# A change to a kernel

A Trainium2 kernel in Tile. Each change is traced through the code before it is run; then its result is given, and at the end why.

## The inputs

From the reference program:

~~~python
D_MODEL = 2048
BATCH = 1
SEQ = 256
DEPTH = 1
DEC_BATCH = 8
DEC_SEQ = 1
PAST_LEN = 1024
PAGE_SIZE = 128
MEM_LEN = 256
CHUNK = 128
G_GROUPS = 8
G_WIDTH = 768
G_GDIM = G_WIDTH // G_GROUPS
SWA_HEADS = 12
SWA_KV = 4
SWA_HD = 64
SWA_WIDTH = SWA_HEADS * SWA_HD
SWA_KV_WIDTH = SWA_KV * SWA_HD
WINDOW = 128
QBLOCK = 128
MEM_HEADS = 4
MEM_HD = 128
MEM_WIDTH = MEM_HEADS * MEM_HD
N_BRANCH = 3
D_FF = 5632
CONV_W = 3
EPS = 1e-6
N_IN = 2 * G_WIDTH + SWA_WIDTH + 2 * SWA_KV_WIDTH + MEM_WIDTH + N_BRANCH * D_MODEL
kernel_name = 'hybrid_gmlp_swa_mem_convffn_step'
_drawn_inputs = setup_inputs
def setup_inputs(seed: int = 0) -> dict:
    key = jax.random.key(seed)
    ks = jax.random.split(key, 32)
    def nrm(k, shape, scale):
        return jax.random.normal(k, shape, jnp.float32) * scale
    win_buf = min(WINDOW, PAST_LEN)
    return {
        'x_prompt': nrm(ks[0], (BATCH, SEQ, D_MODEL), 1.0),
        'x_sample': nrm(ks[1], (DEC_BATCH, DEC_SEQ, D_MODEL), 1.0),
        'cache_swa_k': nrm(ks[2], (DEPTH, DEC_BATCH, win_buf, SWA_KV, SWA_HD), 1.0),
        'cache_swa_v': nrm(ks[3], (DEPTH, DEC_BATCH, win_buf, SWA_KV, SWA_HD), 1.0),
        'cache_mem_k': nrm(ks[4], (DEPTH, DEC_BATCH, MEM_LEN, MEM_HEADS, MEM_HD), 1.0),
        'cache_mem_v': nrm(ks[5], (DEPTH, DEC_BATCH, MEM_LEN, MEM_HEADS, MEM_HD), 1.0),
        'state_conv': nrm(ks[6], (DEPTH, DEC_BATCH, CONV_W - 1, 2 * D_FF), 1.0),
        'mem_prompt': nrm(ks[7], (BATCH, MEM_LEN, D_MODEL), 1.0),
        'norm_mix_g': 1.0 + nrm(ks[8], (DEPTH, D_MODEL), 0.02),
        'w_in': nrm(ks[9], (DEPTH, D_MODEL, N_IN), D_MODEL ** -0.5),
        'gmlp_norm_g': 1.0 + nrm(ks[10], (DEPTH, G_WIDTH), 0.02),
        'gmlp_ws': nrm(ks[11], (DEPTH, G_GROUPS, CHUNK, CHUNK), 0.5 * CHUNK ** -0.5),
        'gmlp_bs': 1.0 + nrm(ks[12], (DEPTH, G_GROUPS, CHUNK), 0.02),
        'attn_sinks': nrm(ks[13], (DEPTH, SWA_HEADS), 0.5),
        'mem_norm_g': 1.0 + nrm(ks[14], (DEPTH, D_MODEL), 0.02),
        'w_mem_kv': nrm(ks[15], (DEPTH, D_MODEL, 2 * MEM_WIDTH), D_MODEL ** -0.5),
        'w_br_g': nrm(ks[16], (DEPTH, G_WIDTH, D_MODEL), G_WIDTH ** -0.5),
        'w_br_a': nrm(ks[17], (DEPTH, SWA_WIDTH, D_MODEL), SWA_WIDTH ** -0.5),
        'w_br_m': nrm(ks[18], (DEPTH, MEM_WIDTH, D_MODEL), MEM_WIDTH ** -0.5),
        'w_out': nrm(ks[19], (DEPTH, D_MODEL, D_MODEL), D_MODEL ** -0.5),
        'norm_ffn_g': 1.0 + nrm(ks[20], (DEPTH, D_MODEL), 0.02),
        'w_up': nrm(ks[21], (DEPTH, D_MODEL, 2 * D_FF), D_MODEL ** -0.5),
        'conv_w': nrm(ks[22], (DEPTH, CONV_W, 2 * D_FF), CONV_W ** -0.5),
        'conv_b': nrm(ks[23], (DEPTH, 2 * D_FF), 0.02),
        'w_down': nrm(ks[24], (DEPTH, D_FF, D_MODEL), D_FF ** -0.5),
        'final_norm_g': 1.0 + nrm(ks[25], (D_MODEL,), 0.02),
    }
def setup_inputs(seed=0):
    import zlib
    import numpy as np
    out = dict(_drawn_inputs(seed))
    spreads = {}
    factors = {'norm_mix_g': 2.766,
     'gmlp_norm_g': 21.27,
     'gmlp_bs': 21.907,
     'attn_sinks': 49.456,
     'mem_norm_g': 21.352,
     'norm_ffn_g': 8.039,
     'conv_b': 10.993,
     'final_norm_g': 20.107,
     'cache_mem_k': 5.028,
     'cache_mem_v': 4.705}
    for name, (base, spread) in spreads.items():
        noise = np.random.default_rng([zlib.crc32(name.encode()), seed]).standard_normal(out[name].shape)
        drawn = base * np.exp(spread * noise) if base else spread * noise
        out[name] = jnp.asarray(drawn.astype(out[name].dtype))
    for name, factor in factors.items():
        out[name] = (out[name] * factor).astype(out[name].dtype)
    return out
~~~

## The kernel

This version passes the check below. Parts that the changes do not touch are left out, as marked.

~~~python
import math
from contextlib import ExitStack
import concourse.bass as bass
import concourse.tile as tile
from concourse import mybir
from concourse.masks import make_identity
from concourse._compat import with_exitstack
F32 = mybir.dt.float32
F32R = mybir.dt.float32r
BF16 = mybir.dt.bfloat16
AF = mybir.ActivationFunctionType
ALU = mybir.AluOpType
AX = mybir.AxisListType
PSUM = bass.MemoryType.PSUM
D = 2048
NP = 256
NS = 8
NT = NP + NS
KB = D // 128
FF = 5632
FB = FF // 128
EPS = 1e-6
# ... lines 23 to 30 left out
class InOrder:
    def __init__(self, tc, eng):
        self.tc, self.eng, self.prev = tc, eng, None
    def __getattr__(self, name):
        f = getattr(self.eng, name)
        def call(*a, **k):
            r = f(*a, **k)
            if self.prev is not None:
# ... lines 39 to 45 left out
def body(ctx, tc, x_prompt, x_sample, cache_swa_k, cache_swa_v, cache_mem_k, cache_mem_v, state_conv,
         mem_prompt, norm_mix_g, w_in, gmlp_norm_g, gmlp_ws, gmlp_bs, attn_sinks, mem_norm_g, w_mem_kv,
         w_br_g, w_br_a, w_br_m, w_out, norm_ffn_g, w_up, conv_w, conv_b, w_down, final_norm_g,
         slope_col,
         y_prompt, y_sample, o_kp, o_vp, o_ks, o_vs, o_mk, o_mv, o_gp, o_gs, o_cp, o_cs):
    nc = tc.nc
    V, S, T, Y, G = (InOrder(tc, e) for e in (nc.vector, nc.scalar, nc.tensor, nc.sync, nc.gpsimd))
    add_, mul_, sub_ = ALU.add, ALU.mult, ALU.subtract
    cst = ctx.enter_context(tc.tile_pool(name="cst", bufs=1))
    res = ctx.enter_context(tc.tile_pool(name="res", bufs=1))
    wp = ctx.enter_context(tc.tile_pool(name="wp", bufs=3))
    sm = ctx.enter_context(tc.tile_pool(name="sm", bufs=4))
    psA = ctx.enter_context(tc.tile_pool(name="psA", bufs=4, space=PSUM))
    psM = ctx.enter_context(tc.tile_pool(name="psM", bufs=4, space=PSUM))
    def acc_t(name="acc"):
        return psA.tile([128, 512], F32, name=name, tag="acc")
    def mis_t(name="mis"):
        return psM.tile([128, 512], F32, name=name, tag="mis")
    TL = {}
    clock = [0]
    def at(slot, fn):
        assert slot > clock[0], (slot, clock[0])
        TL.setdefault(slot, []).append(fn)
    def later(n, fn):
        at(clock[0] + n, fn)
    def pump():
        clock[0] += 1
        for fn in TL.pop(clock[0], ()):
            fn()
    def drain():
        while TL:
            pump()
    def inv_sqrt(dst, v, shape):
        y = sm.tile(shape, F32, name="rs_y", tag="rs_y%d" % shape[1], bufs=2)
        t = sm.tile(shape, F32, name="rs_t", tag="rs_t%d" % shape[1], bufs=2)
        def a():
            S.activation(y, v, AF.Sqrt)
        def b():
            V.reciprocal(y, y)
            V.scalar_tensor_tensor(out=t, in0=y, scalar=-0.5, in1=y, op0=mul_, op1=mul_)
# ... lines 86 to 126 stand in the diff
    xhi = res.tile([128, KB, NT], F32R, name="xhi", tag="xhi")
    xlo = res.tile([128, KB, NT], F32R, name="xlo", tag="xlo")
    gT = cst.tile([128, 64], F32, name="gT")
    cvT = cst.tile([128, 4, 88], F32, name="cvT")
    r_bc = cst.tile([128, NT], F32, name="r_bc")
# ... lines 132 to 192 stand in the diff
    def gains():
        tp = mis_t("gtp")
        T.transpose(out=tp[:, 0:48], in_=grow, identity=ident[:48, :48])
        V.tensor_copy(gT[:, 16:64], tp[:, 0:48])
# ... lines 197 to 203 stand in the diff
        los = [wp.tile([128, 512], F32R, name="wlo", tag="wlo", bufs=6) for _ in range(2)]
        vs = []
        for j in range(2):
            v = (raw[:, j, :n], his[j][:, :n], los[j][:, :n])
            if pairs:
                v = (v[0].rearrange("p (h i d) -> p h i d", h=2, i=3),) + tuple(
                    x.rearrange("p (i h d) -> p h i d", h=2, i=3) for x in v[1:])
            vs.append(v)
        for r, h, l in vs:
# ... lines 213 to 218 stand in the diff
        ws, nxt, pos = {}, 0, 0
        for i, (sp, fn) in enumerate(items):
            if sp is None:
                fn()
                continue
# ... lines 224 to 237 stand in the diff
            fn(ws.pop(i))
# ... lines 239 to 245 stand in the diff
                if pre:
                    pre(kc)
# ... lines 248 to 261 stand in the diff
                        mid(kc)
                    pump()
            return mm
        for kc in range(nkb // 2):
            items.append(((lambda raw, kc=kc: load(raw, kc), 128 * nm, pairs), chunk(kc)))
    def wload(w, c0, n, r0=0):
        def load(raw, kc):
            a = r0 + 256 * kc
            Y.dma_start(raw[:, :, :n], w[a:a + 256, c0:c0 + n].rearrange("(j p) n -> p j n", p=128))
        return load
    def r_evac(name, b0, f=None):
        def evac(m, ps):
            if f is None:
                V.tensor_tensor(R[name][:, b0 + m, :], ps, r_bc, op=mul_)
            else:
                V.scalar_tensor_tensor(out=R[name][:, b0 + m, :], in0=ps, scalar=f, in1=r_bc, op0=mul_, op1=mul_)
        return evac
    win = w_in[0]
    def xab():
        return xhi, xlo
    def f6(name, dt=F32):
        R[name] = R["mix"].tile([128, 6, NT], dt, name=name, tag="f6", bufs=5)
        return R[name]
# ... lines 285 to 294 stand in the diff
        pb = st_pb.enter_context(tc.tile_pool(name="pb", bufs=1))
        R["kvT"] = pb.tile([128, 4, NT], F32, name="kvT")
        R["mkT"] = pb.tile([128, 4, 256], F32, name="mkT")
        R["mv_tm"] = pb.tile([128, 2, 512], F32, name="mv_tm")
        f6("qT")
# ... lines 300 to 316 stand in the diff
    gemm(wload(win, 2304, 512), KB, 4, xab, r_evac("kvT", 0))
    act(lambda: plan())
    def mem_load(i):
        if i < 4:
            ml = M["ml", i] = R["me"].tile([128, 2, 512], F32, name="ml", tag="ml", bufs=2)
            Y.dma_start(ml, mem_prompt[0, :, 512 * i:512 * i + 512].rearrange("(t p) f -> p t f", p=128))
    def mem_prep(kc):
        me = R["me"]
        ml = M["ml", kc // 2][:, :, 256 * (kc % 2):256 * (kc % 2) + 256]
        tp = mis_t("mtp")
        for j in range(2):
            for tb in range(2):
                c = 256 * j + 128 * tb
                T.transpose(out=tp[:, c:c + 128], in_=ml[:, tb, 128 * j:128 * j + 128], identity=ident)
        mhi = me.tile([128, 2, 256], F32R, name="mhi", bufs=2)
        mlo = me.tile([128, 2, 256], F32R, name="mlo", bufs=2)
        g = [gT[:, 16 + 2 * kc + j:17 + 2 * kc + j] for j in range(2)]
        for j in range(2):
            S.activation(mhi[:, j, :], tp[:, 256 * j:256 * j + 256], AF.Copy, scale=g[j])
        for j in range(2):
            V.scalar_tensor_tensor(out=mlo[:, j, :], in0=tp[:, 256 * j:256 * j + 256], scalar=g[j], in1=mhi[:, j, :],
                                   op0=mul_, op1=sub_)
        junk = me.tile([128, 256], BF16, name="junk", bufs=1)
        for tb in range(2):
            S.activation(junk, ml[:, tb, :], AF.Square, accum_out=ssm[:, tb, kc:kc + 1])
        M[kc] = (mhi, mlo)
        if kc % 2:
            later(13, lambda: mem_load(kc // 2 + 2))
    def pre_m(kc):
        if kc == 0:
            f4("qmT")
            R["me"] = st_me.enter_context(tc.tile_pool(name="me", bufs=1, side="right"))
            mem_load(0)
            mem_load(1)
        if kc == 6:
            mem_prep(0)
    gemm(wload(win, 2816, 512), KB, 4, xab, r_evac("qmT", 0, MS), pre=pre_m)
    def mem_norm():
        vm = sm.tile([128, 2], F32, name="vm", bufs=1)
        def a():
            V.reduce_sum(vm, ssm, axis=AX.X)
            V.tensor_scalar(vm, vm, 1.0 / D, EPS, op0=mul_, op1=add_)
            M["n"] = inv_sqrt(rmm, vm, [128, 2])
            M["n"][0]()
        later(3, a)
        later(6, lambda: M["n"][1]())
    def mem_out(c):
        for tb in range(2):
            tr = slice(128 * tb, 128 * tb + 128)
            a = M["acc"][2 * c + tb]
# ... lines 367 to 372 left out
            else:
                S.activation(t, a, AF.Copy, scale=rmm[:, tb:tb + 1])
# ... lines 375 to 379 left out
    def mk_trans(tb):
        tp = mis_t("mktp")
        mk = M["mk", tb]
        for h in range(4):
            T.transpose(out=tp[:, 128 * h:128 * h + 128], in_=mk[:, 128 * h:128 * h + 128], identity=ident)
        later(2, lambda: S.copy(R["mkT"][:, :, 128 * tb:128 * tb + 128], tp.rearrange("p (h t) -> p h t", h=4)))
    def mem_chunk(kc, c):
        def mm(ws):
            if kc == 0 and c == 0:
                M["acc"] = [acc_t("macc") for _ in range(4)]
# ... lines 390 to 394 left out
            for j in range(2):
                hi, lo = ws[j]
                first, last = kc == 0 and j == 0, kc == 7 and j == 1
                for tb in range(2):
                    a = slice(128 * tb, 128 * tb + 128)
                    o = M["acc"][2 * c + tb]
                    T.matmul(o, lhsT=mhi[:, j, a], rhs=hi, start=first, stop=False)
                    T.matmul(o, lhsT=mhi[:, j, a], rhs=lo, start=False, stop=False)
                    T.matmul(o, lhsT=mlo[:, j, a], rhs=hi, start=False, stop=last)
# ... lines 404 to 407 left out
    for kc in range(8):
        for c in range(2):
            items.append(((lambda raw, kc=kc, c=c: wload(w_mem_kv[0], 512 * c, 512)(raw, kc), 512, False),
# ... lines 411 to 415 left out
    for c in range(2):
        gemm(wload(win, 384 * c, 384), KB, 3, xab, r_evac("uT", 3 * c))
    for c in range(2):
        gemm(wload(win, 768 + 384 * c, 384), KB, 3, xab, r_evac("vT", 3 * c))
# ... lines 420 to 432 left out
    def mem_closed():
        st_me.close()
        f4("om_hi", F32R)
        f4("om_lo", F32R)
    def conv_plan(p, b):
        sv = state_conv[0].rearrange("b r (n q i) -> q (b r) n i", q=4, i=32)
        st = {}
        def opening():
            s5 = st["p"] = st_s5.enter_context(tc.tile_pool(name="s5", bufs=1))
            st["crow"] = []
            for c in range(4):
                crow = s5.tile([88, 128], F32, name="crow", bufs=4)
                Y.dma_start(crow, (conv_w[0, c] if c < 3 else conv_b[0]).rearrange("(k p) -> k p", p=128))
                st["crow"].append(crow)
            for c in range(2):
                load(c)
        def load(c):
# ... lines 450 to 453 left out
        def taps_(i):
            tp = mis_t("ctp")
            T.transpose(out=tp[:, 0:88], in_=st["crow"][i], identity=ident[:88, :88])
            later(1, lambda: V.tensor_copy(cvT[:, i, :], tp[:, 0:88]))
        def rows(c, k):
            ns = slice(22 * c + 11 * k, 22 * c + 11 * k + 11)
# ... lines 460 to 464 left out
            def w(i):
                return cvT[:, i, ns].unsqueeze(2).to_broadcast([128, 11, 8])
            def one():
                G.tensor_tensor(P8[:, ns, :], sr[:, :, :, 0], w(0), op=mul_)
                G.tensor_tensor(t1, sr[:, :, :, 1], w(1), op=mul_)
                G.tensor_tensor(P8[:, ns, :], P8[:, ns, :], t1, op=add_)
                if k and c < 2:
                    load(c + 2)
# ... lines 473 to 476 left out
        for c in range(4):
            for k in range(2):
                p(b + 20 + 5 * k + (10 * c if c < 2 else 10 * c + 6), rows, c, k)
        p(b + 65, st_s5.close)
    def swa_plan(p, b):
        st, A, B = {}, {}, {}
        def opening():
            s2 = st["c"] = st_s2.enter_context(tc.tile_pool(name="s2", bufs=1))
            sp = st["p"] = st_s2p.enter_context(tc.tile_pool(name="s2p", bufs=1))
# ... lines 486 to 499 left out
            Y.dma_start(st["sinkb"], attn_sinks[0].partition_broadcast(128))
            Y.dma_start(st["slc"], slope_col)
            for bb in range(4):
                Y.dma_start(st["sinkc"][32 * bb:32 * bb + 12, :], attn_sinks[0].rearrange("(h o) -> h o", o=1))
        def kv_tokens():
            kvT = R["kvT"]
            tp, tp2 = mis_t("vtp"), mis_t("ktp")
            for tb in range(2):
                for q in range(2):
                    c = 128 * (2 * tb + q)
                    T.transpose(out=tp[:, c:c + 128], in_=kvT[:, 2 + q, 128 * tb:128 * tb + 128], identity=ident)
            for q in range(2):
                T.transpose(out=tp2[:, 128 * q:128 * q + 128], in_=kvT[:, q, 128:256], identity=ident)
            def cp():
                S.copy(st["vv_tm"], tp.rearrange("p (a b) -> p a b", a=2))
                S.copy(st["k_tm"], tp2[:, 0:256])
            later(1, cp)
        def kv_tokens_s():
            tp = mis_t("kstp")
            for c in range(4):
                T.transpose(out=tp[:8, 128 * c:128 * c + 128], in_=R["kvT"][:, c, 256:264], identity=ident)
# ... lines 521 to 539 left out
        def biased(t):
# ... lines 541 to 545 left out
            nm = A["nm", t] = sm.tile([128, 2], F32, name="nm")
# ... lines 547 to 549 left out
        def expd(t):
            q, half, i = heads[t]
            h = 6 * q + 3 * half + i
            s, nm = A["s", t], A.pop(("nm", t))
# ... lines 554 to 615 left out
        def load(n, src, b):
# ... lines 617 to 634 left out
        def s_bias(k):
            sS = B["sS", k] = st["s"].tile([128, 129], F32, name="sS", tag="sS", bufs=2)
            V.scalar_tensor_tensor(out=sS, in0=st["Ds"], scalar=st["slc"], in1=B["ps"][:, 0:129], op0=mul_, op1=add_)
            nm = B["nm", k] = sm.tile([128, 1], F32, name="nm1")
            V.reduce_max(nm, sS, axis=AX.X)
            V.tensor_scalar(nm, nm, st["sinkc"], -1.0, op0=ALU.max, op1=mul_)
        def s_exp(k):
            sS, nm = B["sS", k], B["nm", k]
# ... lines 643 to 680 left out
        def s_out(lo):
            for q in range(2):
                for half in range(2):
                    pr = slice(64 * half, 64 * half + 64)
                    o = st["nv"][pr, q].rearrange("p b i -> p i b")[:, 3 * half:3 * half + 3, :]
                    hi = R["oa_hi"][pr, 3 * q:3 * q + 3, 256:264]
# ... lines 687 to 713 left out
    def mem_plan(p):
        A, st = {}, {}
# ... lines 716 to 745 left out
        def s_max():
            nm = A["nm"] = sm.tile([32, 1], F32, name="nm3", bufs=1)
# ... lines 748 to 756 left out
        def s_back():
            tp = A["st2"] = mis_t("stt2")
            for jb in range(2):
                T.transpose(out=tp[:, 32 * jb:32 * jb + 32], in_=A["pS"][:, 128 * jb:128 * jb + 128],
                            identity=ident[:32, :32])
# ... lines 762 to 810 left out
        def maxed(h):
            nm = A["nm", h] = sm.tile([128, 2], F32, name="nm2", bufs=2)
            V.reduce_max(nm, A["ps", h].rearrange("p (a b) -> p a b", a=2), axis=AX.X)
            V.tensor_scalar(nm, nm, -1.0, None, op0=mul_)
        def expd(h):
            p_ = A["p", h] = st["v"].tile([128, 2, 256], F32, name="p_", tag="p_", bufs=2)
            den = A["d", h] = sm.tile([128, 2], F32, name="den2", bufs=2)
            ps, nm = A.pop(("ps", h)), A["nm", h]
# ... lines 819 to 872 left out
    def gmlp_plan(p, b):
        st, A = {}, {}
# ... lines 875 to 885 left out
        def loads():
            for c in range(2):
                Y.dma_start(st["wr", c], gmlp_ws[0, 4 * c:4 * c + 4].rearrange("g t s -> t g s"))
            Y.dma_start(st["bsr"], gmlp_bs[0])
            Y.dma_start(st["gbc"], gmlp_norm_g[0].partition_broadcast(128))
            Y.dma_start(st["w00"], gmlp_ws[0, :, 0, 0].partition_broadcast(8))
            Y.dma_start(st["b00"], gmlp_bs[0, :, 0].partition_broadcast(8))
# ... lines 893 to 897 left out
        def w_trans(c):
            tp = A["w", c] = mis_t("wtp")
            for g in range(4):
                T.transpose(out=tp[:, 128 * g:128 * g + 128], in_=st["wr", c][:, g, :], identity=ident)
        def w_copy(c):
            S.copy(st["wT"][:, 4 * c:4 * c + 4, :], A.pop(("w", c)).rearrange("p (g t) -> p g t", g=4))
        def b_trans():
            tp = A["b"] = mis_t("bstp")
            T.transpose(out=tp[:, 0:8], in_=st["bsr"], identity=ident[:8, :8])
        def b_copy():
            V.tensor_copy(st["bsT"], A.pop("b")[:, 0:8])
        def rows(tb):
            return (128, st["vg"][:, tb, :]) if tb < 2 else (8, st["vs"])
        def v_trans(tb, i):
            n, _ = rows(tb)
            tp = A["v", tb, i] = mis_t("vgtp")
            for k in range(4 - 2 * i):
                T.transpose(out=tp[:n, 128 * k:128 * k + 128], in_=R["vT"][:, 4 * i + k, 128 * tb:128 * tb + n],
                            identity=ident)
        def v_copy(tb, i):
            n, d = rows(tb)
            c = 512 - 256 * i
            V.tensor_copy(d[:, 512 * i:512 * i + c], A.pop(("v", tb, i))[:n, 0:c])
        def v_sq(tb):
            n, d = rows(tb)
            j = st["p"].tile([128, 768], BF16, name="gj")
            S.activation(j[:n], d, AF.Square, accum_out=st["ss"][:n, tb:tb + 1])
        def v_var():
            V.tensor_scalar(st["ss"], st["ss"], 1.0 / 768, EPS, op0=mul_, op1=add_)
            A["n"] = inv_sqrt(st["rv"], st["ss"], [128, 3])
            A["n"][0]()
        def v_norm(tb):
            n, d = rows(tb)
            V.scalar_tensor_tensor(out=d, in0=d, scalar=st["rv"][:n, tb:tb + 1], in1=st["gbc"][:n], op0=mul_, op1=mul_)
        def v_store():
            G.dma_start(o_gp[0, 0], st["vg"][:, 1, :])
            G.dma_start(o_gs[0, :, 0, :], st["vs"])
        def mix(gp):
            ps = A["m", gp] = mis_t("mps")
# ... lines 937 to 940 left out
        def mix_out(gp):
            ps = A.pop(("m", gp))
            for g in range(2):
                gg = 2 * gp + g
                V.tensor_scalar(st["vg"][:, :, 96 * gg:96 * gg + 96],
                                ps[:, 192 * g:192 * g + 192].rearrange("p (t c) -> p t c", t=2),
                                st["bsT"][:, gg:gg + 1], None, op0=add_)
        def m_trans(bp):
            tp = A["t", bp] = mis_t("mtp_")
            for k in range(2):
                for tb in range(2):
                    f = 128 * (2 * bp + k)
                    T.transpose(out=tp[:, 256 * k + 128 * tb:256 * k + 128 * tb + 128], in_=st["vg"][:, tb, f:f + 128],
                                identity=ident)
        def m_mul(bp):
            u = R["uT"][:, 2 * bp:2 * bp + 2, 0:256]
            V.tensor_tensor(u, A.pop(("t", bp)).rearrange("p (b t) -> p b t", b=2), u, op=mul_)
        def s_mix():
            v = st["vs"].rearrange("p (g c) -> p g c", g=8)
            V.tensor_tensor(v, v, st["w00"].unsqueeze(2).to_broadcast([8, 8, 96]), op=mul_)
            V.tensor_tensor(v, v, st["b00"].unsqueeze(2).to_broadcast([8, 8, 96]), op=add_)
        def s_trans():
            tp = A["s"] = mis_t("astp")
            for k in range(6):
                T.transpose(out=tp[:, 8 * k:8 * k + 8], in_=st["vs"][:, 128 * k:128 * k + 128], identity=ident[:8, :8])
        def s_mul():
            V.tensor_tensor(R["uT"][:, :, 256:264], A.pop("s")[:, 0:48].rearrange("p (b t) -> p b t", b=6),
# ... lines 968 to 970 left out
        def o_hi(i):
            k = slice(2 * i, 2 * i + 2)
            S.copy(R["og_hi"][:, k, :], R["uT"][:, k, :])
        def o_lo(i):
            k = slice(2 * i, 2 * i + 2)
            V.tensor_tensor(R["og_lo"][:, k, :], R["uT"][:, k, :], R["og_hi"][:, k, :], op=sub_)
# ... lines 977 to 986 left out
        for tb in range(3):
# ... lines 988 to 993 left out
        for tb in range(3):
# ... lines 995 to 1008 left out
        p(b + 61, st_s1.close)
    def gates(gi):
        for br in range(3):
            def pre(kc, br=br):
                if kc == 0:
                    R["gt", gi, br] = R["gtp%d" % (gi % 2)].tile([128, 4, NT], F32, name="gt", tag="gt")
            def evac(m, ps, br=br):
                gt = R["gt", gi, br]
                V.tensor_tensor(gt[:, m, :], ps, r_bc, op=mul_)
                if m % 2:
                    later(2, lambda: S.activation(gt[:, m - 1:m + 1, :], gt[:, m - 1:m + 1, :], AF.Sigmoid))
            gemm(wload(win, 3328 + D * br + 512 * gi, 512), KB, 4, xab, evac, pre=pre)
    def wload_a(c0):
        def load(raw, kc):
            for j in range(2):
                q, i = (2 * kc + j) // 3, (2 * kc + j) % 3
                for half in range(2):
                    a = 64 * (6 * q + 3 * half + i)
                    Y.dma_start(raw[64 * half:64 * half + 64, j, :], w_br_a[0, a:a + 64, c0:c0 + 512])
        return load
    def open_gt():
        R["gtp1"] = st_gt.enter_context(tc.tile_pool(name="gtp1", bufs=3, side="right"))
    def open_merge():
        drain()
        st_pb.close()
        mg = st_mg.enter_context(tc.tile_pool(name="mg", bufs=1))
        R["m"] = (mg.tile([128, KB, NT], F32R, name="mghi"), mg.tile([128, KB, NT], F32R, name="mglo"))
# ... lines 1036 to 1039 left out
    def branch(gi):
        c0 = 512 * gi
        for br, (ld_, nk, nm) in enumerate(((wload(w_br_g[0], c0, 512), 6, "og"), (wload_a(c0), 6, "oa"),
                                            (wload(w_br_m[0], c0, 512), 4, "om"))):
            def evac(m, ps, br=br):
                g0, gt = R["gt", gi, 0], R["gt", gi, br]
                V.tensor_tensor(gt[:, m, :], ps, gt[:, m, :], op=mul_)
                if br:
                    later(2, lambda: V.tensor_tensor(g0[:, m, :], g0[:, m, :], gt[:, m, :], op=add_))
                if br == 2:
                    hi, lo = (x[:, 4 * gi + m, :] for x in R["m"])
                    later(3, lambda: S.copy(hi, g0[:, m, :]))
                    later(5, lambda: V.tensor_tensor(lo, g0[:, m, :], hi, op=sub_))
            gemm(ld_, nk, 4, lambda nm=nm: (R[nm + "_hi"], R[nm + "_lo"]), evac)
    branch(0)
    gates(2)
    branch(1)
    gates(3)
    branch(2)
    branch(3)
    def square(kb):
        if kb == 0:
            S.activation(ssum, xT[:, kb, :], AF.Square)
            return ssum
        sq = sm.tile([128, NT], F32, name="sq", tag="sq", bufs=4)
        S.activation(sq, xT[:, kb, :], AF.Square)
        return sq
    def open_xg():
        R["xg"] = (res.tile([128, KB, NT], F32R, name="xg_hi", tag="xhi"),
                   res.tile([128, KB, NT], F32R, name="xg_lo", tag="xlo"))
    act(open_xg)
    def out_evac(gi):
        def evac(m, ps):
            kb = 4 * gi + m
            x = xT[:, kb, :]
            hi, lo = (t[:, kb, :] for t in R["xg"])
            g = gT[:, 32 + kb:33 + kb]
            V.tensor_tensor(x, ps, x, op=add_)
            def one():
                S.activation(hi, x, AF.Copy, scale=g)
                sq = square(kb)
                if kb:
                    later(2, lambda: G.tensor_tensor(ssum, ssum, sq, op=add_))
                later(2, lambda: V.scalar_tensor_tensor(out=lo, in0=x, scalar=g, in1=hi, op0=mul_, op1=sub_))
            later(1, one)
        return evac
# ... lines 1086 to 1095 stand in the diff
        st_mix.close()
        ff = R["ff"] = ctx.enter_context(tc.tile_pool(name="ff", bufs=1))
        R["a"] = (ff.tile([128, 24, NT], F32R, name="ahi"), ff.tile([128, 24, NT], F32R, name="alo"))
        R["C"] = [ff.tile([128, 4, 32], F32, name="C%d" % i) for i in range(2)]
        R["CT"] = ff.tile([128, 88, 32], F32, name="CT")
        for c in R["C"]:
            G.memset(c, 0.0)
    act(open_ff)
    def taps(n0, ab, st, a0):
        H, t = st["H", ab], st[ab]
        def bias(m):
            n = n0 + m
            S.activation(t[:, m, :], H[:, m, 2:], AF.Identity, scale=cvT[:, 2, n:n + 1], bias=cvT[:, 3, n:n + 1])
        def tap(m, i):
            n = n0 + m
            V.scalar_tensor_tensor(out=t[:, m, 0:256], in0=H[:, m, i:256 + i], scalar=cvT[:, i, n:n + 1],
                                   in1=t[:, m, 0:256], op0=mul_, op1=add_)
        def rows():
            V.tensor_tensor(t[:, :, 256:264], t[:, :, 256:264], P8[:, n0:n0 + 4, :], op=add_)
            G.tensor_copy(R["C"][ab][:, :, 0:10], H[:, :, 256:266])
        def turn():
            V.transpose(R["CT"][:, n0:n0 + 4, :].rearrange("p n i -> p (n i)"),
                        R["C"][ab].rearrange("p n i -> p (n i)"))
        for m in range(4):
            later(1 + 4 * m, lambda m=m: bias(m))
            later(3 + 4 * m, lambda m=m: tap(m, 1))
            later(5 + 4 * m, lambda m=m: tap(m, 0))
        later(18, rows)
        later(21, turn)
        if ab == 0:
            later(20, lambda: S.activation(t, t, AF.Gelu_apprx_tanh))
            return
        ahi, alo = R["a"]
        for c in range(2):
            o, a = slice(2 * c, 2 * c + 2), slice(a0 + 2 * c, a0 + 2 * c + 2)
            later(20 + 2 * c, lambda o=o: V.tensor_tensor(t[:, o, :], st[0][:, o, :], t[:, o, :], op=mul_))
            later(22 + 2 * c, lambda o=o, a=a: S.copy(ahi[:, a, :], t[:, o, :]))
            later(24 + 2 * c, lambda o=o, a=a: V.tensor_tensor(alo[:, a, :], t[:, o, :], ahi[:, a, :], op=sub_))
    def conv_group(gq, half):
        f0 = 4 * gq if half == 0 else 24 + 4 * gq
        st = {}
        for ab in range(2):
            n0 = f0 + FB * ab
            def pre(kc, ab=ab):
                if kc == 0:
                    st["H", ab] = R["ff"].tile([128, 4, NT + 2], F32, name="H", bufs=2)
                    G.memset(st["H", ab][:, :, 0:2], 0.0)
                    st[ab] = R["ff"].tile([128, 4, NT], F32, name="t", bufs=3)
            def evac(m, ps, n0=n0, ab=ab):
                V.tensor_tensor(st["H", ab][:, m, 2:], ps, r2_bc, op=mul_)
                if m == 3:
                    taps(n0, ab, st, 4 * gq)
            gemm(wload(w_up[0], 128 * n0, 512), KB, 4, lambda: R["xg"], evac, pre=pre)
# ... lines 1149 to 1155 left out
    def down(gi, half, nk):
        def pre(kc):
            if kc == 0 and half == 1 and gi == 0:
                R["y"] = (res.tile([128, 2, D], F32, name="y_tm", tag="xhi"),
                          res.tile([8, D], F32, name="ys_tm", tag="xlo"))
# ... lines 1161 to 1164 left out
            if kc == 2 and half == 1 and gi == 3:
                S.activation(warm, ones[:, 0:1], AF.Sqrt)
            if kc == 0 and half == 1:
                R["yg"] = R["ff"].tile([128, 4, NT], F32, name="yg", bufs=2)
        def evac(m, ps):
            kb = 4 * gi + m
            x = xT[:, kb, :]
            V.tensor_tensor(x, ps, x, op=add_)
            if half == 0:
                return
            yg, g = R["yg"], gT[:, 48 + kb:49 + kb]
            def one():
                sq = square(kb)
                if gi == 3 and m > 1:
                    last_sq.append(sq)
                elif kb:
                    later(2, lambda: G.tensor_tensor(ssum, ssum, sq, op=add_))
                V.tensor_scalar(yg[:, m, :], x, g, None, op0=mul_)
                if gi == 3 and m == 0:
                    R["yt"] = [mis_t("ytp") for _ in range(3)]
# ... lines 1185 to 1193 left out
        gemm(wload(w_down[0], 512 * gi, 512, r0=3072 * half), nk, 4, lambda: R["a"], evac, pre=pre)
    def y_trans(gi, yg, tb):
        np_ = 128 if tb < 2 else 8
        tp = mis_t("ytp")
        for m in range(4):
            T.transpose(out=tp[:np_, 128 * m:128 * m + 128], in_=yg[:, m, 128 * tb:128 * tb + np_], identity=ident)
        c = slice(512 * gi, 512 * gi + 512)
        dst = R["y"][0][:, tb, c] if tb < 2 else R["y"][1][:, c]
        def copy():
            if tb == 1:
                V.tensor_copy(dst, tp[:np_, :])
            else:
                S.copy(dst, tp[:np_, :])
        later(2, copy)
    def y_block(m):
        for tb in range(3):
            np_ = 128 if tb < 2 else 8
            T.transpose(out=R["yt"][tb][:np_, 128 * m:128 * m + 128], in_=R["yg"][:, m, 128 * tb:128 * tb + np_],
                        identity=ident)
# ... lines 1213 to 1221 left out
    nts = [acc_t("nt") for _ in range(3)]
    def sums(q, start, stop):
        for tb in range(3):
            np_ = 128 if tb < 2 else 8
            T.matmul(nts[tb][:np_, 0:1], lhsT=q[:, 128 * tb:128 * tb + np_], rhs=ones[:, 0:1], start=start, stop=stop)
    sums(ssum, True, False)
# ... lines 1228 to 1231 left out
    nv = sm.tile([128, 3], F32, name="nv_", tag="nv_", bufs=2)
    ry = sm.tile([128, 3], F32, name="ry", bufs=1)
    G.memset(nv, 1.0)
    for tb in range(3):
        np_ = 128 if tb < 2 else 8
        V.tensor_scalar(nv[:np_, tb:tb + 1], nts[tb][:np_, 0:1], 1.0 / D, EPS, op0=mul_, op1=add_)
    for f in inv_sqrt(ry, nv, [128, 3]):
        f()
    def scaled_v(dst, src, r):
        V.tensor_scalar(dst, src, r, None, op0=mul_)
    def scaled_s(dst, src, r):
        S.activation(dst, src, AF.Copy, scale=r)
    for k, tb, f in ((0, 0, scaled_v), (0, 1, scaled_s), (1, 0, scaled_v), (1, 1, scaled_v), (2, 0, scaled_s),
                     (2, 1, scaled_v), (3, 0, scaled_s), (3, 1, scaled_v)):
        c = slice(512 * k, 512 * k + 512)
        if (k, tb) == (3, 1):
            scaled_v(ys_tm[:, 0:1536], ys_tm[:, 0:1536], ry[:8, 2:3])
            scaled_v(ys_tm[:, 1536:2048], R["yt"][2][:8, :], ry[:8, 2:3])
            Y.dma_start(y_sample[:, 0, :], ys_tm)
        f(y_tm[:, tb, c], R["yt"][tb] if k == 3 else y_tm[:, tb, c], ry[:, tb:tb + 1])
        Y.dma_start(y_prompt[0, 128 * tb:128 * tb + 128, c], y_tm[:, tb, c])
_INS = ['x_prompt', 'x_sample', 'cache_swa_k', 'cache_swa_v', 'cache_mem_k', 'cache_mem_v', 'state_conv',
        'mem_prompt', 'norm_mix_g', 'w_in', 'gmlp_norm_g', 'gmlp_ws', 'gmlp_bs', 'attn_sinks', 'mem_norm_g',
# ... lines 1255 to 1259 left out
def kernel(**inputs):
# ... lines 1261 to 1265 left out
    def add(name, a):
        arrays[f"in_{name}_dram"] = a
        args.append(nc.dram_tensor(f"in_{name}_dram", a.shape, mybir.dt.from_np(a.dtype), kind="ExternalInput").ap())
# ... lines 1269 to 1275 left out
    for i, shape in enumerate(_OUTS):
        args.append(nc.dram_tensor(f"out_{i}_dram", shape, F32, kind="ExternalOutput").ap())
# ... lines 1278 to 1281 left out
~~~

## The check

Each version is built for the chip and then run in the instruction-level simulator with its race detector on. The run must end, and the outputs must be finite and agree with the reference within bounds. A version can fail by a data race, a semaphore race, a deadlock, NaN or inf, wrong values, a read of memory that it has not written, or a refusal by the build. The simulator fills memory that was never written with NaN and refuses most reads of bytes that still belong to an earlier tile. Tile gives a tile its slot at its first write; tiles of one tag take their slots in the order in which the code first writes them, while other ready work may be reordered; a deadlock over slots is found when the kernel is built.

## Change 1, to the kernel above

~~~diff
--- before.py
+++ after.py
@@ -86,41 +86,37 @@
             V.tensor_tensor(t, t, v, op=mul_)
             V.scalar_tensor_tensor(out=dst, in0=t, scalar=1.5, in1=y, op0=add_, op1=mul_)
         return a, b
-    def token_norm(srcs, out):
+    def token_norm(src, dst):
         st = {}
         def a():
             tp = st["tp"] = mis_t("ntp")
-            for tb in range(3):
-                np_ = 128 if tb < 2 else 8
-                for i, q in enumerate(srcs):
-                    T.matmul(tp[:np_, tb:tb + 1], lhsT=q[:, 128 * tb:128 * tb + np_], rhs=ones[:, 0:1],
-                             start=i == 0, stop=i == len(srcs) - 1)
-            v = st["v"] = sm.tile([128, 3], F32, name="nv_", tag="nv_", bufs=2)
-            G.memset(v, 1.0)
+            T.matmul(tp[:, :NT], lhsT=ones, rhs=src, start=True, stop=True)
         def b():
-            tp, v = st["tp"], st["v"]
-            V.tensor_scalar(v[:, 0:2], tp[:, 0:2], 1.0 / D, EPS, op0=mul_, op1=add_)
-            V.tensor_scalar(v[:8, 2:3], tp[:8, 2:3], 1.0 / D, EPS, op0=mul_, op1=add_)
-            st["f"] = inv_sqrt(out, v, [128, 3])
-            st["f"][0]()
-        return a, b, lambda: st["f"][1]()
-    def spread(r, dst):
-        st = {}
-        def a():
-            dg = st["dg"] = sm.tile([128, NT], F32, name="dg", tag="sq", bufs=4)
-            V.tensor_scalar(dg[:, 0:128], ident, r[:, 0:1], None, op0=mul_)
-            V.tensor_scalar(dg[:, 128:256], ident, r[:, 1:2], None, op0=mul_)
-            V.tensor_scalar(dg[:8, 256:264], ident[:8, :8], r[:8, 2:3], None, op0=mul_)
-        def b():
-            tp, dg = mis_t("stp"), st["dg"]
-            T.matmul(tp[:, 0:256], lhsT=ones, rhs=dg[:, 0:256], start=True, stop=True)
-            T.matmul(tp[:, 256:264], lhsT=ones[:8, :], rhs=dg[:8, 256:264], start=True, stop=True)
-            V.tensor_copy(dst, tp[:, :NT])
-        return a, b
+            v = st["v"] = sm.tile([128, NT], F32, name="nvb", tag="sq", bufs=4)
+            V.tensor_scalar(v, st["tp"][:, :NT], 1.0 / D, EPS, op0=mul_, op1=add_)
+            S.activation(dst, v, AF.Sqrt)
+        def c():
+            y = st["y"] = sm.tile([128, NT], F32, name="nyb", tag="sq", bufs=4)
+            V.reciprocal(y, dst)
+        def d():
+            v, y = st["v"], st["y"]
+            V.scalar_tensor_tensor(out=dst, in0=y, scalar=-0.5, in1=y, op0=mul_, op1=mul_)
+            V.tensor_tensor(v, dst, v, op=mul_)
+            V.scalar_tensor_tensor(out=dst, in0=v, scalar=1.5, in1=y, op0=add_, op1=mul_)
+        return a, b, c, d
+    st_ld = ExitStack()
+    ld = st_ld.enter_context(tc.tile_pool(name="ld", bufs=1, side="right"))
+    xls = [ld.tile([128, 2, 256], F32, name="xl%d" % i) for i in range(8)]
+    xs = ld.tile([128, 128], F32, name="xs")
+    gm = ld.tile([128, 128], F32, name="gm")
+    grow = ld.tile([48, 128], F32, name="grow")
+    ones = cst.tile([128, 128], F32, name="ones")
+    G.memset(ones, 1.0)
+    G.memset(gm, 0.0)
+    S.dma_start(xs, x_sample.rearrange("b o (k f) -> (b o k) f", f=128))
+    S.dma_start(gm[0:16, :], norm_mix_g[0].rearrange("(k p) -> k p", p=128))
     ident = cst.tile([128, 128], F32, name="ident")
     make_identity(nc, ident)
-    ones = cst.tile([128, 128], F32, name="ones")
-    G.memset(ones, 1.0)
     warm = cst.tile([128, 1], F32, name="warm")
     S.activation(warm, ones[:, 0:1], AF.Sqrt)
     xT = res.tile([128, KB, NT], F32, name="xT")
@@ -132,61 +128,76 @@
     r2_bc = cst.tile([128, NT], F32, name="r2_bc")
     P8 = cst.tile([128, 88, 8], F32, name="P8")
     ssum = cst.tile([128, NT], F32, name="ssum")
-    rx = cst.tile([128, 3], F32, name="rx")
     ST = cst.tile([128, 2, 32], F32, name="ST")
     pTs = cst.tile([128, 2, 32], F32, name="pTs")
     ssm = cst.tile([128, 2, 8], F32, name="ssm")
     rmm = cst.tile([128, 2], F32, name="rmm")
     R, M, held = {}, {}, {}
-    st_ld, st_mix, st_pb, st_me, st_gt, st_s2, st_s2p, st_s3k, st_s3v, st_s1, st_s5, st_mg = (
-        ExitStack() for _ in range(12))
-    ld = st_ld.enter_context(tc.tile_pool(name="ld", bufs=1))
-    xls = [ld.tile([128, 2, 256], F32, name="xl%d" % i) for i in range(8)]
-    xs = ld.tile([8, D], F32, name="xs")
-    gm = ld.tile([16, 128], F32, name="gm")
-    grow = ld.tile([48, 128], F32, name="grow")
+    st_mix, st_pb, st_me, st_gt, st_s2, st_s2p, st_s3k, st_s3v, st_s1, st_s5, st_mg = (
+        ExitStack() for _ in range(11))
+    NP_ = slice(0, NP)
+    NS_ = slice(NP, NT)
     def x_load(i):
         Y.dma_start(xls[i], x_prompt[0, :, 256 * i:256 * i + 256].rearrange("(t p) f -> p t f", p=128))
-        if i == 0:
-            Y.dma_start(gm, norm_mix_g[0].rearrange("(k p) -> k p", p=128))
-            Y.dma_start(xs, x_sample[:, 0, :])
         if i == 7:
             for j, g in enumerate((mem_norm_g[0], norm_ffn_g[0], final_norm_g)):
                 Y.dma_start(grow[16 * j:16 * j + 16, :], g.rearrange("(k p) -> k p", p=128))
+    def x_first():
+        tg, tx = mis_t("gtp"), mis_t("xstp")
+        T.transpose(out=tx[:, 0:128], in_=xs, identity=ident)
+        T.transpose(out=tg[:, 0:128], in_=gm, identity=ident)
+        tps = [mis_t("xtp")[:, NP_] for _ in range(2)]
+        for j in range(2):
+            for t in range(2):
+                T.transpose(out=tps[j][:, 128 * t:128 * t + 128], in_=xls[0][:, t, 128 * j:128 * j + 128], identity=ident)
+        rows = tx[:, 0:128].rearrange("p (b k) -> p k b", k=KB)
+        gx = sm.tile([128, KB, NS], F32, name="gx", bufs=1)
+        V.tensor_copy(gT[:, 0:16], tg[:, 0:16])
+        V.tensor_tensor(gx, rows, gT[:, 0:16].unsqueeze(2).to_broadcast([128, KB, NS]), op=mul_)
+        S.activation(xhi[:, 0, NP_], tps[0], AF.Copy, scale=gT[:, 0:1])
+        S.copy(xhi[:, :, NS_], gx)
+        V.tensor_scalar(xhi[:, 1, NP_], tps[1], gT[:, 1:2], None, op0=mul_)
+        V.scalar_tensor_tensor(out=xlo[:, 0, NP_], in0=tps[0], scalar=gT[:, 0:1], in1=xhi[:, 0, NP_],
+                               op0=mul_, op1=sub_)
+        V.tensor_tensor(xlo[:, :, NS_], gx, xhi[:, :, NS_], op=sub_)
+        def second():
+            V.scalar_tensor_tensor(out=xlo[:, 1, NP_], in0=tps[1], scalar=gT[:, 1:2], in1=xhi[:, 1, NP_],
+                                   op0=mul_, op1=sub_)
+        def kept():
+            x_kept(0, tps)
+            V.tensor_copy(xT[:, :, NS_], rows)
+            G.tensor_tensor(gx, xT[:, :, NS_], xT[:, :, NS_], op=mul_)
+            later(4, lambda: V.reduce_sum(ssum[:, NS_], gx.rearrange("p k b -> p b k"), axis=AX.X))
+        return second, kept
     def x_parts(k0):
-        if k0 == 0:
-            tp = mis_t("gtp")
-            T.transpose(out=tp[:, 0:16], in_=gm, identity=ident[:16, :16])
-            V.tensor_copy(gT[:, 0:16], tp[:, 0:16])
         xl = xls[k0 // 2]
         tps = []
         for j in range(2):
-            kb = k0 + j
             tp = mis_t("xtp")
             js = slice(128 * j, 128 * j + 128)
-            T.transpose(out=tp[:, 0:128], in_=xl[:, 0, js], identity=ident)
-            T.transpose(out=tp[:, 128:256], in_=xl[:, 1, js], identity=ident)
-            T.transpose(out=tp[:, 256:264], in_=xs[:, 128 * kb:128 * kb + 128], identity=ident[:8, :8])
-            tps.append(tp[:, :NT])
+            for t in range(2):
+                T.transpose(out=tp[:, 128 * t:128 * t + 128], in_=xl[:, t, js], identity=ident)
+            tps.append(tp[:, NP_])
         for j in range(2):
-            S.activation(xhi[:, k0 + j, :], tps[j], AF.Copy, scale=gT[:, k0 + j:k0 + j + 1])
+            S.activation(xhi[:, k0 + j, NP_], tps[j], AF.Copy, scale=gT[:, k0 + j:k0 + j + 1])
         for j in range(2):
-            V.scalar_tensor_tensor(out=xlo[:, k0 + j, :], in0=tps[j], scalar=gT[:, k0 + j:k0 + j + 1],
-                                   in1=xhi[:, k0 + j, :], op0=mul_, op1=sub_)
+            V.scalar_tensor_tensor(out=xlo[:, k0 + j, NP_], in0=tps[j], scalar=gT[:, k0 + j:k0 + j + 1],
+                                   in1=xhi[:, k0 + j, NP_], op0=mul_, op1=sub_)
         return tps
     def x_kept(k0, tps):
-        S.copy(xT[:, k0, :], tps[0])
-        V.tensor_copy(xT[:, k0 + 1, :], tps[1])
-        sq = [sm.tile([128, NT], F32, name="sq", tag="sq", bufs=4) if k0 + j else ssum for j in range(2)]
+        S.copy(xT[:, k0, NP_], tps[0])
+        V.tensor_copy(xT[:, k0 + 1, NP_], tps[1])
+        sq = [sm.tile([128, NT], F32, name="sq", tag="sq", bufs=4)[:, NP_] if k0 + j else ssum[:, NP_]
+              for j in range(2)]
         S.activation(sq[0], tps[0], AF.Square)
         if k0 < KB - 2:
-            G.tensor_tensor(sq[1], xT[:, k0 + 1, :], xT[:, k0 + 1, :], op=mul_)
+            G.tensor_tensor(sq[1], xT[:, k0 + 1, NP_], xT[:, k0 + 1, NP_], op=mul_)
         else:
             S.activation(sq[1], tps[1], AF.Square)
         E = G if k0 < KB - 2 else V
         if k0:
-            E.tensor_tensor(ssum, ssum, sq[0], op=add_)
-        E.tensor_tensor(ssum, ssum, sq[1], op=add_)
+            E.tensor_tensor(ssum[:, NP_], ssum[:, NP_], sq[0], op=add_)
+        E.tensor_tensor(ssum[:, NP_], ssum[:, NP_], sq[1], op=add_)
     def x_pair(k0):
         if k0 < KB:
             x_kept(k0, x_parts(k0))
@@ -197,7 +208,7 @@
     items = []
     def act(fn):
         items.append((None, fn))
-    def split(load, n, pairs):
+    def split(load, n, pairs, between=None):
         raw = wp.tile([128, 2, 512], F32, name="raw", tag="raw", bufs=4)
         load(raw)
         his = [wp.tile([128, 512], F32R, name="whi", tag="whi", bufs=6) for _ in range(2)]
@@ -213,6 +224,8 @@
             S.copy(h, r)
         for r, h, l in vs:
             V.tensor_tensor(l, r, h, op=sub_)
+            if between and r is vs[0][0]:
+                between()
         return list(zip(his, los))
     def run():
         chunks = [i for i, it in enumerate(items) if it[0]]
@@ -224,14 +237,16 @@
             look = pos + (0 if pos == 0 else 1 if pos < 4 else 2)
             while nxt < len(chunks) and nxt <= look:
                 if nxt == 0:
+                    x_load(0)
                     wake = mis_t("wake")
+                    for _ in range(6):
+                        T.matmul(wake[:, 0:128], lhsT=ones, rhs=ones, start=True, stop=True)
+                    second, held["x"] = x_first()
                     for _ in range(5):
                         T.matmul(wake[:, 0:128], lhsT=ones, rhs=ones, start=True, stop=True)
-                    x_load(0)
-                    held["x"] = x_parts(0)
-                    for _ in range(3):
-                        T.matmul(wake[:, 0:128], lhsT=ones, rhs=ones, start=True, stop=True)
-                ws[chunks[nxt]] = split(*items[chunks[nxt]][0])
+                    ws[chunks[0]] = split(*items[chunks[0]][0], between=second)
+                else:
+                    ws[chunks[nxt]] = split(*items[chunks[nxt]][0])
                 nxt += 1
                 if nxt < 8:
                     x_load(nxt)
@@ -239,7 +254,7 @@
             pos += 1
     def blk(t, m):
         return t[:, 128 * m:128 * m + 128]
-    def gemm(load, nkb, nm, ab, evac, pairs=False, pre=None, mid=None, banks=None):
+    def gemm(load, nkb, nm, ab, evac, pairs=False, pre=None, mid=None, banks=None, lead=False):
         st = {}
         def chunk(kc):
             def mm(ws):
@@ -248,14 +263,20 @@
                 if kc == 0:
                     st["acc"] = banks() if banks else [acc_t() for _ in range(nm)]
                 ahi, alo = ab()
+                def three(m, j):
+                    o, kb = st["acc"][m][:, :NT], 2 * kc + j
+                    hi, lo = blk(ws[j][0], m), blk(ws[j][1], m)
+                    T.matmul(o, lhsT=hi, rhs=ahi[:, kb, :], start=kb == 0, stop=False)
+                    T.matmul(o, lhsT=hi, rhs=alo[:, kb, :], start=False, stop=False)
+                    T.matmul(o, lhsT=lo, rhs=ahi[:, kb, :], start=False, stop=kb == nkb - 1)
+                early = lead and kc == 0
+                if early:
+                    for m in range(nm):
+                        three(m, 0)
                 for m in range(nm):
                     o = st["acc"][m][:, :NT]
-                    for j in range(2):
-                        kb = 2 * kc + j
-                        hi, lo = blk(ws[j][0], m), blk(ws[j][1], m)
-                        T.matmul(o, lhsT=hi, rhs=ahi[:, kb, :], start=kb == 0, stop=False)
-                        T.matmul(o, lhsT=hi, rhs=alo[:, kb, :], start=False, stop=False)
-                        T.matmul(o, lhsT=lo, rhs=ahi[:, kb, :], start=False, stop=kb == nkb - 1)
+                    for j in range(early, 2):
+                        three(m, j)
                     if kc == nkb // 2 - 1:
                         evac(m, o)
                     if mid and m == 0:
@@ -285,10 +306,10 @@
     def f4(name, dt=F32):
         R[name] = R["mix"].tile([128, 4, NT], dt, name=name, tag="f4", bufs=3)
         return R[name]
-    def pre_q0(kc):
+    def mid_q0(kc):
+        x_pair(2 * kc + 2)
         if kc == 0:
-            x_kept(0, held.pop("x"))
-            x_pair(2)
+            held.pop("x")()
     def open_mix():
         st_ld.close()
         R["mix"] = st_mix.enter_context(tc.tile_pool(name="mix", bufs=1))
@@ -300,17 +321,11 @@
         for m in range(3):
             r_evac("qT", 0, QS)(m, held[m])
     def x_norm():
-        a, b, c = token_norm([ssum], rx)
-        d, e = spread(rx, r_bc)
-        later(1, a)
-        later(2, b)
-        later(5, c)
-        later(5, d)
-        later(8, e)
+        for f, n in zip(token_norm(ssum, r_bc), (1, 2, 4, 6)):
+            later(n, f)
         later(9, gains)
         later(10, open_mix)
-    gemm(wload(win, 1536, 384), KB, 3, xab, held.__setitem__, pairs=True, pre=pre_q0,
-         mid=lambda kc: kc and x_pair(2 * kc + 2))
+    gemm(wload(win, 1536, 384), KB, 3, xab, held.__setitem__, pairs=True, mid=mid_q0, lead=True)
     act(x_norm)
     gemm(wload(win, 1536 + 384, 384), KB, 3, xab, r_evac("qT", 3, QS), pairs=True,
          banks=lambda: [acc_t(), mis_t("acc_"), mis_t("acc_")])
@@ -1086,10 +1101,8 @@
     for gi in range(4):
         gemm(wload(w_out[0], 512 * gi, 512), KB, 4, lambda: R["m"], out_evac(gi))
     def open_ff():
-        a, b, c = token_norm([ssum], rx)
-        d, e = spread(rx, r2_bc)
         later(3, lambda: S.activation(warm, ones[:, 0:1], AF.Sqrt))
-        for f, n in ((a, 7), (b, 9), (c, 12), (d, 13), (e, 16)):
+        for f, n in zip(token_norm(ssum, r2_bc), (7, 9, 12, 14)):
             later(n, f)
         st_mg.close()
         st_gt.close()
~~~

### Trace

1. The diff, hunk by hunk.
   - `token_norm(src, dst)`: one `mis` bank `ntp`, two `sq`-tag tiles, four stages; `spread` is gone. `ld` moves to `side="right"`; `xs` and `gm` become [128,128]; `ones` moves ahead of `ident`; two loads move to the scalar queue.
   - `rx` goes. `x_first` is new: `mis` tiles `tg`, `tx` and two `xtp`, plus `gx` (tag `gx`, 1 slot). `x_parts` and `x_kept` narrow to columns 0:256.
   - `split` gains `between`; `run` issues `wake` matmuls before and after `x_first`.
   - `gemm` gains `three` and `lead`. `pre_q0` becomes `mid_q0`, with `x_pair` ahead of the kept part.
   - `x_norm` and `open_ff` use four stages at 1, 2, 4, 6 and 7, 9, 12, 14.

2. `token_norm`: `T.matmul(tp[:, :NT], lhsT=ones, rhs=src...)` gives the partition sum on all 128 rows, 264 columns, 1056 bytes, inside one bank. Stage b forms v and sqrt(v), c takes y = 1/sqrt, and d forms -0.5y², times v, plus 1.5, times y. That is the same Newton step as `inv_sqrt`. `dst` is written in b, before c reads it. `sq` has 4 slots; two are taken here, and each is last read in d. The arithmetic holds.

3. Sample layout: `"b o (k f) -> (b o k) f"` puts b·16+k on the partition, 8·16 = 128. After the transpose, column b·16+k is seen through `"p (b k) -> p k b"` as [128,16,8], matching `xhi[:, :, NS_]`. `gm` rows 16 to 127: are they unwritten when the full-identity transpose reads them? `G.memset(gm, 0.0)` covers them, and the DMA overwrites rows 0:16 under a Tile dependency.

4. `ssum[:, NS_]`: is it written before stage a? `kept` schedules `reduce_sum` four ticks later. q0 runs 8 chunks × 3 pumps, so that falls well ahead of `x_norm`. Columns 0:256 are first written by `S.activation(sq[0], ...)` with `ssum[:, NP_]`.

5. `ld` on the right: `later(10, open_mix)` closes `st_ld`, and `gains` reads `grow` at 9. `me`, also on the right, opens later in `pre_m`, so no right-hand pool is opened over `ld` in between. `xs` falls from 8 KiB to 512 bytes per partition, so space shrinks.

6. `mis` slots in the wake-up part. `psM` has `bufs=4`, and every `mis_t` has the tag `mis`. First writes in code order: `wake` (6 matmuls), `tx`, `tg`, xtp0, xtp1. Does xtp1 find a slot? `wake` is written again by 5 matmuls later on the tensor queue, so it stays. `tx` is read again in `kept`. `tg` is last read by `V.tensor_copy(gT[:, 0:16], tg[:, 0:16])`, the first vector instruction printed, which needs only the transpose of `tg`. So xtp1 takes the slot of `tg`; no cycle here.

7. State after `split` of chunk 0. `wake` ends with the 5 matmuls and frees its slot. `tx` still has `V.tensor_copy(xT[:, :, NS_], rows)` ahead. xtp0 still has `S.copy(xT[:, k0, NP_], tps[0])` and the Square. xtp1 still has `V.tensor_copy(xT[:, k0 + 1, NP_], tps[1])`. All of those stand in `kept`, which only `held.pop("x")()` calls. Three slots are held and one is free.

8. Chunk 0 of q0. `early` issues three(m,0) for m = 0, 1, 2; then m = 0 issues three(0,1), and `mid_q0(0)` runs. Its first line is `x_pair(2 * kc + 2)`, that is x_pair(2), and only then comes `held.pop("x")()`. `x_parts(2)` first writes xtp2, which takes the slot of `wake`, then xtp3. For xtp3 the live tiles are `tx`, xtp0, xtp1, xtp2: four out of four.

9. Who could free a slot for xtp3?
   - xtp2: after its two reads in `x_parts`, `S.copy(xT[:, 2, NP_], tps[0])` and a Square remain. On the scalar engine they come after `S.activation(xhi[:, 3, NP_], tps[1], ...)`, which reads xtp3.
   - xtp0: its copy and Square are scalar instructions in `kept`, behind the same activation.
   - xtp1 and `tx`: vector copies in `kept`, behind `V.scalar_tensor_tensor(out=xlo[:, 3, NP_], in0=tps[1]...)`, which reads xtp3.

   Each release thus stands behind a reader of xtp3, and xtp3's transposes need the release.

10. Could the scheduler lift the `kept` instructions over those readers? V, S and T are `InOrder` wrappers that keep `self.prev` and act `if self.prev is not None`. The lines that act are left out, but the class, by its name and that state, chains each call after the previous one on its engine. Under such a chain no reordering helps. Before the change, `x_kept(0, held.pop("x"))` ran ahead of `x_pair(2)`, so xtp0 and xtp1 were released first; and the old prologue had no `tx` that outlived it. Both margins are now gone.

11. Remaining places. `three` keeps start only at kb == 0 and stop only at the last kb; `range(early, 2)` with True starts at 1, so no product is lost or doubled. `second` runs after the first low part and before chunk 0's j = 1 matmuls in code order. In the second q gemm, two `acc_` tiles plus one `ntp` make three of four `mis` slots; r_bc is complete at tick 6, before `open_mix` at 10. In `open_ff`, r2_bc is complete at 14; the printed H evacuation reads it.

12. Weighing: the values, layout and pools trace sound. The fault met is the slot cycle of steps 8 and 9: five `mis` tiles live at once over four banks, in the first chunk, on every schedule that respects per-engine order. The build should find it before any run. The doubt left is the omitted body of `InOrder`. The forecast is a deadlock over the `mis` slots at xtp3.

Verdict before the run: it deadlocks (chance of passing: 8 in 100).

### Result

The version deadlocked.

~~~text
DeadlockException: Deadlock detected!
Tile xtp_173 (needed by I-174, InstMatmult from kernel.py::37) is waiting for a slot of tag 'mis' of pool 'psM' (bufs=4); all of that tag's slots are held by xstp_121, xtp_124, xtp_125, xtp_170.
Tile raw_355 (needed by I-356, InstDMACopy from kernel.py::37) is waiting for a slot of tag 'raw' (without tag= or offset=, a tile's tag is its name) of pool 'wp' (bufs=4); all of that tag's slots are held by raw_202, raw_213, raw_261, raw_308.
If the tiles on a line above must be live at the same time, raise bufs= for their tag or give some of them another tag.
  line 1291, in kernel: with tile.TileContext(nc) as tc:
~~~

## Trying a fix

Steps 8 and 9 found this: `xtp_173` is xtp3, and holders `xstp_121`, `xtp_124`, `xtp_125`, `xtp_170` are `tx`, xtp0, xtp1, xtp2. `raw_355` likely stalls behind it. In `mid_q0`, the kept part must run before `x_pair(2)`, releasing three holders.

~~~diff
--- before.py
+++ after.py
@@ -308,7 +308,7 @@
         return R[name]
     def mid_q0(kc):
-        x_pair(2 * kc + 2)
         if kc == 0:
             held.pop("x")()
+        x_pair(2 * kc + 2)
     def open_mix():
         st_ld.close()
~~~

The copies and Square of xtp0 and xtp1 and the last read of `tx` now precede every reader of xtp3, so slots come free without it. The swap also closes a hidden fault: `x_kept(2, ...)` would have added to `ssum` before the first Square wrote it. The wake-up part still needs five `mis` tiles in turn, but `tg` frees early. The remaining risk is a later fault that the deadlock hid, in left-out lines or in pool space. Chance of passing: 87 in 100.

The patched version passed the check.

The run confirms that the order in `mid_q0` is the cause; the patched version was not run on a chip. The patch cures the fault and keeps the rest of change 1. It gives up only the lead that `x_pair(2)` had over `kept`. The `ssum` fault named in the forecast follows from the code, but no run showed it alone, since the failing build stopped first.

## Why change 1 failed

The rule is in the message: a tile waits until a slot of its tag is free. At least one holder's release must therefore not wait, by its engine's order or through a dependence, for an instruction that uses the waiting tile. Here all four releases stood behind readers of xtp3. Before the change, `x_kept(0, held.pop("x"))` in `pre_q0` ran ahead of `x_pair(2)`, and no sample tile outlived the prologue, so the first pair was always released in time.

On a chip. The build stops while the instructions are being ordered, so no program exists and nothing reaches a chip.

The trace in hindsight. The forecast of a deadlock was right, by the real cause. Steps 7 to 9 decided it, and they hold. Step 10 rested on the left-out body of `InOrder`; the result fits a per-engine chain but does not print it. Step 6's claim that xtp1 takes the slot of `tg` is consistent, since `tg` is not among the holders, and neither is `wake`, as step 7 had it.

Step 4 missed the order of the two `x_kept` calls. In the failing version `x_kept(2, ...)` comes first and adds to `ssum[:, NP_]`, which nothing has written; the Square of pair 0 then overwrites the sum. So step 12's finding that the values trace sound does not hold for that version, and the swap mends this as well. The failing build did not reach the arithmetic of `token_norm` or the sample layout; the patched version keeps both and passed. The trace did not foresee the `raw` wait.

To carry over. When a change keeps tiles alive across a deferred closure, count the live tiles of the tag at each first write up to that closure. Where they fill the slots, check that at least one release does not wait for the tile that needs the slot. Check also that a running sum is still first written before it is first added to.
